# A change to a kernel

A Trainium2 kernel in Tile. Each change is traced through the code before it is run; then its result is given, and at the end why.

## The inputs

From the reference program:

~~~python
D_MODEL = 1024
BATCH = 1
SEQ = 256
DEPTH = 2
N_MIXERS = 4
GROUP_WIDTH = D_MODEL // N_MIXERS
HEAD_DIM = 64
N_GROUP_HEADS = GROUP_WIDTH // HEAD_DIM
D_FF = 4 * D_MODEL
N_MOD = 6
RMS_EPS = 1e-6
NEG_INF = -1e30
ROPE_THETA = 500000.0
ROPE_DIM = HEAD_DIM // 4
CONV_WIDTH = 3
CMP_BLOCK = 32
CMP_STRIDE = 16
CMP_HIDDEN = 2 * HEAD_DIM
SLC_BLOCK = 64
N_SLC = 16
N_INIT_BLOCKS = 1
N_LOCAL_BLOCKS = 2
FORCE_BONUS = 1e4
WINDOW = 512
Q_BLOCK = 128
N_BRANCH = 3
GLA_DK = HEAD_DIM // 2
GLA_DV = HEAD_DIM
GLA_RANK = 16
GLA_TAU = 16.0
GLA_CHUNK = 64
GMLP_CHUNK = 128
GMLP_DIM = GROUP_WIDTH // N_GROUP_HEADS
SPLIT_SIZES = (
    GROUP_WIDTH, GROUP_WIDTH, GROUP_WIDTH,
    GROUP_WIDTH, 2 * N_BRANCH * HEAD_DIM, N_BRANCH * N_GROUP_HEADS,
    N_GROUP_HEADS * GLA_DK, N_GROUP_HEADS * GLA_DK,
    N_GROUP_HEADS * GLA_DV, N_GROUP_HEADS * GLA_DV, GLA_RANK,
    GROUP_WIDTH, GROUP_WIDTH,
)
D_IN_PROJ = sum(SPLIT_SIZES)
N_EVEN = (DEPTH + 1) // 2
N_ODD = DEPTH // 2
def setup_inputs(seed=0):
    out = dict(first_inputs(seed))
    for name, value in second_inputs(seed + 1).items():
        if name != "x":
            out[name + "_2"] = value
    return out
def setup_inputs(seed=0):
    import zlib
    import numpy as np
    out = dict(_drawn_inputs(seed))
    spreads = {}
    factors = {'cmp_pos': 3.625,
     'gdn_a_log_2': 4.105,
     'gdn_dt_bias_2': 3.112,
     'gdn_norm_2': 6.528,
     'sb_q_norm_2': 8.0,
     'sb_k_norm_2': 8.0}
    for name, (base, spread) in spreads.items():
        noise = np.random.default_rng([zlib.crc32(name.encode()), seed]).standard_normal(out[name].shape)
        drawn = base * np.exp(spread * noise) if base else spread * noise
        out[name] = __import__('jax').numpy.asarray(drawn.astype(out[name].dtype))
    for name, factor in factors.items():
        out[name] = (out[name] * factor).astype(out[name].dtype)
    return out
~~~

## The kernel

This version passes the check below. Parts that the changes do not touch are left out, as marked.

~~~python
from contextlib import ExitStack
import numpy as np
import concourse.bass as bass
import concourse.tile as tile
from concourse import mybir
from concourse._compat import with_exitstack
F32 = mybir.dt.float32
F32R = mybir.dt.float32r
BF16 = mybir.dt.bfloat16
I32 = mybir.dt.int32
AF = mybir.ActivationFunctionType
ALU = mybir.AluOpType
AX = mybir.AxisListType
D = 1024
S = 256
KD = 8
EPS = 1e-6
NEG = -1e30
HYB_PER = 22
TWO_PI = 2.0 * np.pi
def _consts():
    p = np.arange(128)
    r, c = p[:, None], p[None, :]
    same = (r // 64) == (c // 64)
# ... lines 25 to 57 left out
    first = {k: np.ascontiguousarray(v, dtype=np.float32).reshape(128, -1) for k, v in out.items()}
    out = {}
    out["negtri"] = np.where(r >= c, -1.0, 0.0)
    out["strict"] = r < c
    for lv in range(6):
        b = 1 << lv
        m = (r // (2 * b) == c // (2 * b)) & (r // b % 2 == 0) & (c // b % 2 == 1)
        out[f"mt{lv}"] = m
        if lv == 0:
            out["m0"] = m.T
    out["mneg_st"] = np.where(r >= c, NEG, 0.0)
# ... lines 69 to 73 left out
    out["rsin"] = np.sin(ang.astype(np.float32))
    dt = t[None, :] - p[:, None]
    for h in range(4):
        lg = np.log1p(-(2.0 ** (-5.0 - h)))
        out[f"dec{h}"] = np.where(dt >= 0, np.exp(np.maximum(dt, 0) * lg), 0.0) / 16.0
    second = {k: np.ascontiguousarray(v, dtype=np.float32).reshape(128, -1) for k, v in out.items()}
    return first, second
def _lay(d):
    off, o = {}, 0
    for k, v in d.items():
        off[k] = (o, v.shape[1])
        o += v.shape[1]
    return off, o, np.concatenate(list(d.values()), axis=1)
_C1, _C2 = _consts()
_OFF1, _N1, _ARR1 = _lay(_C1)
_OFF2, _N2, _ARR2 = _lay(_C2)
LATER = 100
ORDER1 = (6, 7, 4, 5, 0, 1, 2, 3)
PACE = (0.0, 0.0, 0.0)
FILL = (2.5, 2.5, 2.5)
W_BUFS, MW_BUFS, HL_BUFS, U_BUFS, H_BUFS = 4, 4, 3, 35, 34
class Prog:
    def __init__(self, ctx, tc, t, stop=99):
        self.tc, self.nc, self.t, self.stop = tc, tc.nc, t, stop
        P = bass.MemoryType.PSUM
        self.cst = ctx.enter_context(tc.tile_pool(name="cst", bufs=1))
        self.wp = ctx.enter_context(tc.tile_pool(name="wp", bufs=W_BUFS))
        self.mwp = ctx.enter_context(tc.tile_pool(name="mwp", bufs=MW_BUFS))
        self.hlp = ctx.enter_context(tc.tile_pool(name="hlp", bufs=HL_BUFS))
        self.up = ctx.enter_context(tc.tile_pool(name="up", bufs=1))
        self.sp = ctx.enter_context(tc.tile_pool(name="sp", bufs=1))
        self.psA = ctx.enter_context(tc.tile_pool(name="psA", bufs=2, space=P))
        self.psM = ctx.enter_context(tc.tile_pool(name="psM", bufs=1, space=P))
        self.psX = ctx.enter_context(tc.tile_pool(name="psX", bufs=3, space=P))
        self.n = 0
        self.queue, self.pace, self.due = [], 0.0, 0.0
    def nm(self, s):
        self.n += 1
        return f"{s}{self.n}"
    def U(self, *shape, dt=F32, s="u"):
        if int(np.prod(shape)) <= 260:
            return self.up.tile([128, *shape], dt, name=self.nm(s), tag="h", bufs=H_BUFS)
        return self.up.tile([128, *shape], dt, name=self.nm(s), tag="u", bufs=U_BUFS)
    def C(self, *shape, dt=F32, s="c", p=128):
        return self.cst.tile([p, *shape], dt, name=self.nm(s))
    def V(self, *shape, dt=F32, s="v", bufs=8):
        return self.sp.tile([128, *shape], dt, name=self.nm(s), tag=f"v{int(np.prod(shape))}", bufs=bufs)
    def A(self, *shape):
        return self.psA.tile([128, *shape], F32, name=self.nm("pa"), tag="pa")
    def X(self, *shape):
        return self.psX.tile([128, *shape], F32, name=self.nm("px"), tag="px")
    def O(self, *shape):
        return self.psX.tile([128, *shape], F32, name=self.nm("po"), tag="po", bufs=2)
    def c1(self, k):
        o, n = _OFF1[k]
        return self.con1[:, o:o + n]
    def c2(self, k):
        return self.con2[k]
    def load2(self, *groups):
        self.con2 = {}
        for g in groups:
            o = _OFF2[g[0]][0]
            n = sum(_OFF2[k][1] for k in g)
            c = self.U(n, s="con")
            self.nc.gpsimd.dma_start(c, self.t["const2"][:, o:o + n])
            for k in g:
                self.con2[k] = c[:, _OFF2[k][0] - o:_OFF2[k][0] - o + _OFF2[k][1]]
    def act(self, out, in_, func, **kw):
        return self.nc.scalar.activation(out=out, in_=in_, func=func, **kw)
    def copy(self, out, in_):
        return self.nc.scalar.copy(out, in_)
    def tt(self, out, a, b, op, e=None):
        return (e or self.nc.vector).tensor_tensor(out=out, in0=a, in1=b, op=op)
    def mul(self, out, a, b):
        return self.tt(out, a, b, ALU.mult)
    def add(self, out, a, b):
        return self.tt(out, a, b, ALU.add)
    def sub(self, out, a, b):
        return self.tt(out, a, b, ALU.subtract)
    def ts(self, out, a, s1, op0, s2=None, op1=None, e=None):
        kw = {} if op1 is None else {"op1": op1}
        return (e or self.nc.vector).tensor_scalar(out=out, in0=a, scalar1=s1, scalar2=s2, op0=op0, **kw)
    def stt(self, out, a, s, b, op0, op1, e=None):
        return (e or self.nc.vector).scalar_tensor_tensor(out=out, in0=a, scalar=s, in1=b, op0=op0, op1=op1)
    def mm(self, out, lhsT, rhs, start=True, stop=True):
        return self.nc.tensor.matmul(out, lhsT=lhsT, rhs=rhs, start=start, stop=stop, skip_group_check=True)
    def tr(self, out, in_):
        return self.nc.tensor.transpose(out, in_, self.c1("ident"))
    def zero(self, t):
        self.nc.gpsimd.memset(t, 0.0)
        return t
    def bc(self, a, k):
        return a[:, None, :].to_broadcast([128, k, a.shape[-1]])
    def rsqrt(self, out, in_, scale, eps=None):
        self.act(out, in_, AF.Ln, scale=scale, bias=self.eps)
        self.act(out, out, AF.Exp, scale=-0.5)
    def sigmoid(self, out, in_):
        self.ts(out, in_, -40.0, ALU.max)
        self.act(out, out, AF.Exp, scale=-1.0)
        self.act(out, out, AF.Ln, bias=1.0)
        self.act(out, out, AF.Exp, scale=-1.0)
    def split(self, src, hi, lo):
        self.copy(hi, src)
        self.sub(lo, src, hi.bitcast(F32))
    def load(self, ap, n):
        w = self.wp.tile([128, 2048], F32, name=self.nm("w"), tag="w")
        ins = self.nc.sync.dma_start(w[:, :n], ap)
        self.due += self.pace
        self.last_load = ins
        while self.due >= 1.0:
            self.due -= 1.0
            self.mod_step()
        return w[:, :n]
    def mod_step(self):
        if self.queue:
            with self.tc.issue_after(getattr(self.last_load, "ins", self.last_load)), self.later(LATER):
                if next(self.queue[0], 0) == 0:
                    self.queue.pop(0)
    def load_split(self, ap, nk, n):
        w = self.load(ap, nk * n)
        parts = []
        hk = (nk + 1) // 2
        for a, b in ((0, hk), (hk, nk)):
            h = self.hlp.tile([128, 1024], F32R, name=self.nm("wh"), tag="wh")
            l = self.hlp.tile([128, 1024], F32R, name=self.nm("wl"), tag="wl")
            c = slice(0, (b - a) * n)
            self.split(w[:, a * n:b * n], h[:, c], l[:, c])
            parts += [(h[:, k * n:k * n + n], l[:, k * n:k * n + n]) for k in range(b - a)]
        return parts
    def mm3(self, out, wh, wl, xh, xl, first, last):
        self.mm(out, wh, xh, first, False)
        self.mm(out, wh, xl, False, False)
        self.mm(out, wl, xh, False, last)
    def chunk_a(self, ap, nk, nt, xs, order=None):
        w = self.load_split(ap, nk, nt * 128)
        ps = self.A(nt, S)
        order = order or range(nk)
        for i, k in enumerate(order):
            for n in range(nt):
                c = slice(n * 128, (n + 1) * 128)
                self.mm3(ps[:, n], w[k][0][:, c], w[k][1][:, c], *xs[k], i == 0 and n == 0, i == nk - 1 and n == nt - 1)
        return ps
    def deep_a(self, aps, nk, xs):
        ps = self.A(S)
        for i, ap in enumerate(aps):
            w = self.load_split(ap, nk, 128)
            for k in range(nk):
                self.mm3(ps, *w[k], *xs[i * nk + k], i + k == 0,
                         i == len(aps) - 1 and k == nk - 1)
        return ps
    def chunk_b(self, aps, nk, nc_, xs):
        ps = [self.A(nc_) for _ in range(2)]
        for i, ap in enumerate(aps):
# ... lines 227 to 236 left out
    def silu_c(self, ap):
        c = self.V(KD)
        self.nc.gpsimd.dma_start(c, ap)
        s = self.V(KD)
        self.sigmoid(s, c)
        self.mul(c, c, s)
        rep = self.C(KD, 32)
        self.copy(rep, c[:, :, None].to_broadcast([128, KD, 32]))
        return rep
    def mod(self, crep, wap, v, bias, out):
        ps = self.psM.tile([128, 512], F32, name=self.nm("pm"), tag="pm")
        for k in range(KD):
            w = self.mwp.tile([128, 1024], F32, name=self.nm("mw"), tag="mw")
# ... lines 250 to 253 left out
            if k < KD - 1:
                yield 1
        row = self.V(512, s="row", bufs=2)
        self.copy(row, ps)
        ab = self.V(2, KD, s="ab")
        for k in range(2):
# ... lines 260 to 263 left out
        self.add(ab[:, 0], ab[:, 0], ab[:, 1])
        self.add(out, ab[:, 0], bias)
    def sums(self, parts, src, **kw):
        q = self.U(S, s="sq")
        self.act(q, src, AF.Square, **kw)
        self.running(parts, q)
    def running(self, parts, q):
        if len(parts) == 2:
            self.add(parts[0], parts[0], parts[1])
            parts.pop()
        parts.append(q)
    def psum_of(self, accs):
        ps = self.X(S)
        for i, a in enumerate(accs):
            self.mm(ps, self.ones, a, i == 0, i == len(accs) - 1)
        return ps
    def rstd(self, accs, n):
        ps = self.psum_of(accs)
        r = self.U(S, s="rstd")
        self.rsqrt(r, ps, 1.0 / n)
        return r
    def norm_mod(self, r, scale, shift):
        hs = []
        for c in range(4):
            x = self.x[:, 2 * c:2 * c + 2]
            h = self.U(2, S, s="h")
            self.mul(h, x, self.bc(r, 2))
            for j in range(2):
                k = 2 * c + j
                self.act(h[:, j], h[:, j], AF.Identity, scale=scale[:, k:k + 1], bias=shift[:, k:k + 1])
            hi = self.U(2, S, dt=F32R, s="hh")
            lo = self.U(2, S, dt=F32R, s="hl")
            self.split(h, hi, lo)
            hs += [(hi[:, j], lo[:, j]) for j in range(2)]
        return hs
    def split_u(self, src):
        hi = self.U(2, S, dt=F32R, s="oh")
        lo = self.U(2, S, dt=F32R, s="ol")
        self.split(src, hi, lo)
        return [(hi[:, j], lo[:, j]) for j in range(2)]
    def start(self):
        nc, t = self.nc, self.t
        self.con1 = self.C(_N1, s="con1")
        nc.sync.dma_start(self.con1, t["const1"])
        self.x = self.C(KD, S, s="x")
        nc.sync.dma_start(self.x, t["x"])
        self.eps = self.C(1, s="eps")
        nc.vector.memset(self.eps, EPS)
        self.ones = self.C(128, s="ones")
        nc.vector.memset(self.ones, 1.0)
        self.identb = self.C(128, dt=BF16, s="identb")
        nc.vector.tensor_copy(self.identb, self.c1("ident"))
        self.mqk = self.C(128, dt=BF16, s="mqk")
        nc.vector.tensor_copy(self.mqk, self.c1("mneg_qk"))
    def rope_tables(self):
        nc = self.nc
        pi = self.U(S, dt=I32, s="pos")
        nc.gpsimd.dma_start(pi, self.t["pos"])
        pf = self.U(S, s="posf")
        nc.vector.tensor_copy(pf, pi)
        self.rc = self.C(2, S, s="rope")
        a = self.U(2, S, s="ang")
        self.ts(a[:, 1], pf, self.c1("invf"), ALU.mult)
        self.ts(a[:, 0], a[:, 1], float(np.pi / 2), ALU.add)
        k = self.U(2, S, s="angk")
        self.ts(k, a, float(1.0 / TWO_PI), ALU.mult)
        self.ts(k, k, 12582912.0, ALU.add)
        self.ts(k, k, -12582912.0, ALU.add)
        c1 = np.float32(6.28125)
        c2 = np.float32(TWO_PI - 6.28125)
        c2 = np.frombuffer((np.frombuffer(c2.tobytes(), np.uint32) & np.uint32(0xFFFFF000)).tobytes(), np.float32)[0]
        c3 = float(TWO_PI - float(c1) - float(c2))
        for cc in (float(c1), float(c2), c3):
            self.stt(a, k, -cc, a, ALU.mult, ALU.add)
        lim = 3.1415925
        self.ts(a, a, lim, ALU.min, -lim, ALU.max)
        self.act(self.rc, a, AF.Sin)
        self.rcos, self.rsin = self.rc[:, 0], self.rc[:, 1]
    def weave(self, fill, *gens):
        gens = list(gens)
        due = 0.0
        while gens:
            gens = [g for g in gens if next(g, 0) is None]
            due += fill
            while due >= 1.0:
                due -= 1.0
                self.mod_step()
    def vec(self, ap, n, tag):
        v = self.sp.tile([128, n], F32, name=self.nm("vec"), tag=tag, bufs=2)
        self.nc.gpsimd.dma_start(v, ap)
        return v
    def block1_vecs(self, l):
        t = self.t
        v = {}
        vec = self.vec(t["vec1"][l], 94, "vec1")
        o = 0
        for k, n in (("norm", 32), ("bmod", 48), ("conv", 6), ("gain", 8)):
            v[k] = vec[:, o:o + n]
            o += n
        return v
    def mods(self, blk, l, which, v):
        w = self.t[f"wmod{blk}"][l]
        if "m" not in v:
            v["done"] = set()
            v["m"] = self.sp.tile([128, 6, KD], F32, name=self.nm("mods"), tag="mods", bufs=2)
            v["s"] = self.sp.tile([128, 6, KD], F32, name=self.nm("modsc"), tag="modsc", bufs=2)
# ... lines 370 to 380 left out
    def mod_of(self, v, i, kind="m"):
        while i not in v["done"]:
            if next(self.queue[0], 0) == 0:
                self.queue.pop(0)
        return v[kind][:, i]
    def drain(self):
        while self.queue:
            for _ in self.queue.pop(0):
                pass
    def zeros1(self):
        z = {}
        for k, sh in (("kz0", (2, S)), ("kz1", (2, S)), ("z0", (16, 32)), ("z1", (16, 32)), ("Kbd", (2, 128)),
                      ("Vbd", (256,)), ("pc", (2, 128)), ("lrT", (S,)), ("w2b", (128,)),
                      ("qz0", (4, 128)), ("qz1", (4, 128)), ("kdz", (4, 128)), ("qiz", (4, 128))):
            z[k] = self.zero(self.U(*sh, s=k))
        self.nc.gpsimd.memset(z["lrT"][:17], 1.0)
        return z
    def mixer1(self, l, v, hs, z):
        R = {}
        self.mix_out = [None] * 8
        self.weave(FILL[l], self.proj1(l, hs, R), self.nsa(l, R, z, v), self.gla(l, R, z, v), self.gmlp(l, R, v),
                   self.conv3(R, v))
# ... lines 403 to 421 left out
        ps = self.chunk_a(wi[6], 8, 2, hs)
# ... lines 423 to 445 left out
    def group(self, m, o, v):
        acc = self.U(2, S)
        self.act(acc, o, AF.Square)
        r = self.rstd([acc[:, 0], acc[:, 1]], 256)
        for j in range(2):
            self.stt(o[:, j], o[:, j], v["gain"][:, 2 * m + j:2 * m + j + 1], r, ALU.mult, ALU.mult)
        self.mix_out[2 * m:2 * m + 2] = self.split_u(o)
    def nsa(self, l, R, z, v):
        nc, t = self.nc, self.t
        while "tm" not in R:
            yield
        q, kw, tm = R["q"], R["kw"], R["tm"]
        gates = [tm[tt][0][:, 0:12] for tt in range(2)]
        vsw = [[tm[tt][0][:, 28 + 64 * b:92 + 64 * b] for b in range(2)] for tt in range(2)]
        kr = kw[:, 0]
        pr = self.X(2, S)
        self.mm(pr, self.c1("rot"), q)
        pk = self.X(S)
        self.mm(pk, self.c1("rot"), kr)
        qr = self.U(2, S, s="qr")
        t1 = self.U(2, S)
        self.mul(t1, pr, self.bc(self.rsin, 2))
        self.mul(qr, q, self.bc(self.rcos, 2))
        self.add(qr, qr, t1)
        t2 = self.U(2, S)
        self.mul(t2[:, 0], pk, self.rsin)
# ... lines 472 to 475 left out
        self.mm(psw, self.c1("swap"), krr)
        self.copy(z["kz0"][0:64, 0], krr[0:64])
        nc.vector.tensor_copy(z["kz1"][64:128, 1], krr[64:128])
        self.copy(z["kz0"][64:128, 1], psw[64:128])
        nc.vector.tensor_copy(z["kz1"][0:64, 0], psw[0:64])
        yield
        g = self.V(2, 12, s="gate")
        for tt in range(2):
            self.ts(g[:, tt], gates[tt], -40.0, ALU.max)
        self.act(g, g, AF.Exp, scale=-1.0)
        self.ts(g, g, 1.0, ALU.add)
        nc.vector.reciprocal(out=g, in_=g)
        g3 = g.rearrange("p t (h b) -> p t h b", b=3)
        po = self.O(2, S)
        n = 0
        comp = self.nsa_cmp(l, q, kw, z, g3, R)
        next(comp)
        yield
        for tt in range(2):
            nk = tt + 1
            for p in range(2):
                for b in range(2):
                    ps = self.X(2, nk * 128)
                    self.mm(ps, qr[:, p, tt * 128:(tt + 1) * 128], z[f"kz{b}"][:, :, 0:nk * 128], True, False)
                    self.mm(ps[:, :, tt * 128:nk * 128], self.identb, self.bc(self.mqk, 2), False, True)
                    m = self.V(2, s="m2", bufs=16)
                    nc.vector.tensor_reduce(out=m, in_=ps, axis=AX.X, op=ALU.max)
                    self.ts(m, m, -0.125, ALU.mult)
                    pe = self.U(2, nk * 128)
                    sm = self.V(2, s="s2", bufs=16)
                    for h in range(2):
                        self.act(pe[:, h], ps[:, h], AF.Exp, scale=0.125, bias=m[:, h:h + 1], accum_out=sm[:, h:h + 1])
                    nc.vector.reciprocal(out=sm, in_=sm)
                    self.mul(sm, sm, g3[:, tt, 2 * p:2 * p + 2, 1 + b])
                    for h in range(2):
                        self.ts(pe[:, h], pe[:, h], sm[:, h:h + 1], ALU.mult)
                    pt = self.X(nk, 2, 128)
                    for st in range(nk):
                        for h in range(2):
                            self.tr(pt[:, st, h], pe[:, h, st * 128:(st + 1) * 128])
                    pts = self.U(nk, 2, 128)
                    if b:
                        self.copy(pts, pt)
                    else:
                        nc.vector.tensor_copy(pts, pt)
                    for st in range(nk):
                        for h in range(2):
                            self.mm(po[64 * h:64 * h + 64, p, tt * 128:(tt + 1) * 128], vsw[st][b],
                                    pts[:, st, h], n == 0 and st == 0, False)
                    n += 1
                    next(comp, 0)
                    yield
        for _ in comp:
            yield
        for p in range(2):
            for tt in range(2):
                self.mm(po[:, p, tt * 128:(tt + 1) * 128], z["Vbd"][:, 128 * p:128 * p + 128], R["pcT"][:, tt],
                        False, p == 1 and tt == 1)
        o = self.U(2, S, s="nsa")
        self.copy(o, po)
        self.group(1, o, v)
    def nsa_cmp(self, l, q, kw, z, g3, R):
        nc, t = self.nc, self.t
        w1 = [self.load(t["cw1"][l, j], 2048).rearrange("p (a n) -> p a n", a=16) for j in range(2)]
        cw = self.sp.tile([128, 224], F32, name=self.nm("cw"), tag="cw", bufs=1)
# ... lines 541 to 543 left out
        for j in range(2):
            pos = cw[:, 192 + 16 * j:208 + 16 * j]
            for par in range(2):
                rows = slice(64 * par, 64 * par + 64)
                src = kw[:, 1] if par == j else psc
                win = bass.AP(tensor=src.tensor, offset=src[rows].offset + par,
                              ap=[list(src[rows].ap[0]), [2, 16], [16, 15]])
                self.add(z[f"z{j}"][rows, :, 0:15], win, pos[rows, :, None].to_broadcast([64, 16, 15]))
        yield
        pre = self.X(128)
# ... lines 554 to 559 left out
        pres = self.U(128)
        self.copy(pres, pre)
        ph = self.X(256)
        self.mm(ph, pres, self.c1("sel"))
# ... lines 564 to 580 left out
        for tt in range(2):
# ... lines 582 to 586 left out
        for tt in range(2):
# ... lines 588 to 594 left out
        sm = self.V(8, s="sm")
        nc.vector.tensor_reduce(out=sm, in_=ce, axis=AX.X, op=ALU.add)
        nc.vector.reciprocal(out=sm, in_=sm)
        self.mul(sm.rearrange("p (t h) -> p t h", t=2), sm.rearrange("p (t h) -> p t h", t=2), g3[:, :, :, 0])
        for tt in range(2):
# ... lines 600 to 604 left out
        for tt in range(2):
# ... lines 606 to 608 left out
    def gla(self, l, R, z, gv):
# ... lines 610 to 616 left out
        lv = [self.U(256, s="lv") for _ in range(2)]
        for tt in range(2):
# ... lines 619 to 621 left out
        for tt in range(2):
            self.tr(pl[0:16, tt * 128:(tt + 1) * 128], lr[tt])
        self.copy(z["lrT"][0:16, :], pl[0:16, :])
        px = self.X(2, 128)
        for tt in range(2):
# ... lines 627 to 629 left out
        self.act(a, a, AF.Exp, scale=-1.0)
        self.act(a, a, AF.Ln, bias=1.0)
        la = self.U(2, 128)
        self.stt(la, px, 0.0, a, ALU.min, ALU.subtract)
        yield
        pb = self.X(S)
        for tt in range(2):
            self.mm(pb[:, tt * 128:(tt + 1) * 128], la[:, tt], self.c1("tri16"))
        b = self.U(4, 64, s="b")
        self.copy(b.rearrange("p n t -> p (n t)"), pb)
        d1 = self.U(4, 64)
        d4 = self.U(4, 64)
        self.sub(d1, b, b[:, :, 32:33].to_broadcast([128, 4, 64]))
        self.sub(d4, b[:, :, 63:64].to_broadcast([128, 4, 64]), b)
        e1, e2, e3 = self.U(4, 64), self.U(4, 64), self.U(4, 64)
        self.act(e2, d1, AF.Exp, scale=-1.0)
        self.act(e1, d1, AF.Exp)
        self.act(e3, b, AF.Exp)
        self.act(d4, d4, AF.Exp)
        sc = 32.0 ** -0.5
        yield
        while "lqk" not in R:
            yield
        lqk = R["lqk"]
# ... lines 654 to 657 left out
        for tt in range(2):
            for h in range(4):
                rows = slice(32 * h, 32 * h + 32)
                cols = slice(tt * 128, tt * 128 + 128)
                self.stt(z[f"qz{tt}"][rows, h], qf[rows, cols], sc, f(e1)[rows, cols], ALU.mult, ALU.mult)
        for n in range(4):
            cols = slice(n * 64, n * 64 + 64)
            o = (n % 2) * 64
            self.stt(z["qiz"][:, n, o:o + 64], qf[:, cols], sc, e3[:, n], ALU.mult, ALU.mult)
        yield
        kd = self.U(S)
        self.mul(kd, kf, f(d4))
        pkd = self.X(2, 128)
        for tt in range(2):
            self.tr(pkd[:, tt], kd[:, tt * 128:(tt + 1) * 128])
        for n in range(3):
            rows = slice((n % 2) * 64, (n % 2) * 64 + 64)
            self.copy(z["kdz"][rows, n], pkd[rows, n // 2])
        po = self.O(2, S)
        state = None
        first = True
        sts = []
        for n in range(3):
            pkv = self.X(256)
            self.mm(pkv, z["kdz"][:, n], lv[n // 2])
            s = self.U(256, s="st")
            self.mul(s, pkv, self.c1("bd"))
            if state is not None:
                self.stt(s, state, e3[:, n, 63:64], s, ALU.mult, ALU.add)
            state = s
            sts.append(s)
            yield
        for tt in range(2):
            pa = self.X(4, 128)
            self.mm(pa, ke[:, tt * 128:(tt + 1) * 128], z[f"qz{tt}"])
            at = self.U(4, 128, s="at")
            self.mul(at, pa, self.bc(self.c1("tri"), 4))
            for h in range(4):
                p, o = h // 2, 64 * (h % 2)
                self.mm(po[o:o + 64, p, tt * 128:(tt + 1) * 128], lv[tt][:, 64 * h:64 * h + 64], at[:, h],
                        tt == 0 and h < 2, False)
            yield
        for n in range(1, 4):
            for p in range(2):
                self.mm(po[:, p, (n // 2) * 128:(n // 2) * 128 + 128], sts[n - 1][:, 128 * p:128 * p + 128],
                        z["qiz"][:, n], False, n == 3 and p == 1)
        sq = self.U(2, S)
        self.act(sq, po, AF.Square)
        pn = self.X(2, S)
        self.mm(pn, self.c1("blk64"), sq)
        r = self.U(2, S)
        self.rsqrt(r, pn, 1.0 / 64)
        while "lg" not in R:
            yield
        lg = R["lg"]
        sg = self.U(2, S)
        self.sigmoid(sg, lg)
        self.mul(lg, lg, sg)
        self.mul(r, r, po)
        self.mul(r, r, lg)
        self.group(2, r, gv)
    def gmlp(self, l, R, v):
        nc, t = self.nc, self.t
        while "lg" not in R:
            yield
        tm = R["tm"]
        ws = self.U(4, 128, s="ws")
        nc.gpsimd.dma_start(ws, t["ws"][l])
        wb = self.U(2, 128, s="wb")
        nc.gpsimd.dma_start(wb, t["gb"][l])
        self.mul(ws, ws, self.bc(self.c1("triu"), 4))
        pm = self.O(2, S)
        for tt in range(2):
            yield
            mv = tm[tt][1][:, 78:334].rearrange("p (g c) -> p g c", g=4)
            s1 = self.V(4, s="ln1")
            nc.vector.tensor_reduce(out=s1, in_=mv, axis=AX.X, op=ALU.add)
            self.ts(s1, s1, 1.0 / 64, ALU.mult)
            vn = self.U(4, 64, s="vn")
            self.sub(vn, mv, s1[:, :, None].to_broadcast([128, 4, 64]))
            sq = self.U(4, 64)
            self.act(sq, vn, AF.Square)
            s2 = self.V(4, s="ln2")
            nc.vector.tensor_reduce(out=s2, in_=sq, axis=AX.X, op=ALU.add)
            self.rsqrt(s2, s2, 1.0 / 64)
            self.mul(vn, vn, s2[:, :, None].to_broadcast([128, 4, 64]))
            for g in range(4):
                o = 64 * (g % 2)
                self.mm(pm[o:o + 64, g // 2, tt * 128:(tt + 1) * 128], vn[:, g], ws[:, g],
                        tt == 0 and g < 2, tt == 1 and g > 1)
        o = self.U(2, S, s="gm")
        pv = pm.rearrange("p a (n t) -> p a n t", n=2)
        ov = o.rearrange("p a (n t) -> p a n t", n=2)
        self.add(ov, pv, wb[:, :, None, :].to_broadcast([128, 2, 2, 128]))
        while "mu" not in R:
            yield
        self.mul(o, o, R["mu"])
        self.group(3, o, v)
    def layer1(self, l, sx, r):
        t = self.t
        v = self.v1[l]
        hs = self.norm_mod(r, self.mod_of(v, 1, "s"), self.mod_of(v, 0))
        z = self.zeros1()
        self.mixer1(l, v, hs, z)
        sx, r = self.post1(self.tiles2(t["wo1"][l], self.mix_out, ORDER1), self.mod_of(v, 2, "s"), sx)
        hs = self.norm_mod(r, self.mod_of(v, 4, "s"), self.mod_of(v, 3))
        hid = []
        for c in range(16):
            ps = self.chunk_a(t["wup1"][l, c], 8, 2, hs)
            r = self.U(2, S, s="relu")
            self.act(r, ps, AF.Relu)
            self.mul(r, r, r)
            hid += self.split_u(r)
        return self.post1(self.tiles1(t["wdn1"][l], 2, 16, hid), self.mod_of(v, 5, "s"), sx)
    def post1(self, tiles, b, sx):
        ts_, yy, xt, t2 = [None] * KD, [], [], []
        for j, y in tiles:
            t = self.U(S, s="t")
            self.act(t, y, AF.Copy, scale=b[:, j:j + 1])
            ts_[j] = t
            self.sums(yy, y)
# ... lines 779 to 784 left out
        px = self.psum_of(xt)
        u = self.U(S, s="u")
        self.mul(u, r, p2)
        self.stt(u, px, 2.0, u, ALU.mult, ALU.add)
        self.mul(u, u, r)
        new = self.U(S, s="sx")
# ... lines 791 to 810 left out
    def silu_mul(self, out, x, y):
        self.sigmoid(out, x)
        self.mul(out, out, x)
        if y is not None:
            self.mul(out, out, y)
    def conv4(self, ps, w):
# ... lines 817 to 828 left out
        return s
    def unit(self, y, scale):
        sq = self.U(2, S)
        self.act(sq, y, AF.Square)
        ps = self.X(2, S)
        self.mm(ps, self.ones, sq)
        self.rsqrt(sq, ps, 1.0)
        if scale == 1.0:
            self.mul(y, y, sq)
        else:
            self.stt(y, y, scale, sq, ALU.mult, ALU.mult)
        return y
    def hybrid(self, v, hs, out):
        nc = self.nc
        self.load2(("negtri", "strict"), ("mt0", "m0", "mt1", "mt2"), ("mt3", "mt4", "mt5"), ("mneg_st", "mneg_dec"))
        self.mst = self.U(128, dt=BF16, s="mst")
        nc.vector.tensor_copy(self.mst, self.c2("mneg_st"))
        self.mdec = self.U(128, dt=BF16, s="mdec")
        nc.vector.tensor_copy(self.mdec, self.c2("mneg_dec"))
        self.negones = self.U(128, s="negones")
        nc.vector.memset(self.negones, -1.0)
        R = {}
        self.weave(FILL[2], self.proj2(v, hs, R), self.gdn(v, R, out), self.stick(v, R, out))
# ... lines 852 to 883 left out
        self.nc.vector.reciprocal(out=q, in_=q)
# ... lines 885 to 894 left out
    def gdn_gates(self, v, gab):
# ... lines 896 to 898 left out
        for tt in range(2):
            self.add(x[:, tt], gab[tt][0], v["dtb"])
            self.ts(beta[:, tt], gab[tt][1], -40.0, ALU.max)
        self.act(beta, beta, AF.Exp, scale=-1.0)
        self.ts(beta, beta, 1.0, ALU.add)
        nc.vector.reciprocal(out=beta, in_=beta)
        l = self.V(2, 4, s="gl")
        self.act(l, x, AF.Abs)
        self.act(l, l, AF.Exp, scale=-1.0)
# ... lines 908 to 912 left out
        for tt in range(2):
# ... lines 914 to 918 left out
        G = self.V(2, 4, s="G")
# ... lines 920 to 928 left out
    def gdn(self, v, R, out):
# ... lines 930 to 937 left out
        st = {}
        for hp in range(2):
# ... lines 940 to 943 left out
            for tt in range(2):
# ... lines 945 to 962 left out
                L = self.U(2, 128, s="L")
                self.mul(L, pk[:, 0], b2(gt["beta"][:, tt, hh]))
                self.mul(L, L, pd)
                AT = self.U(2, 128, s="AT")
# ... lines 967 to 970 left out
                T = self.U(2, 128, s="T")
                X = self.U(2, 128, s="X")
# ... lines 973 to 981 left out
        for lv in range(1, 6):
            for g in st.values():
# ... lines 984 to 986 left out
                Q = self.U(2, 128, s="Q")
# ... lines 988 to 991 left out
                X = self.U(2, 128, s="X")
                if lv < 5:
                    for h in range(2):
                        self.mm(p3[:, 1, h], Q[:, h], g["T"][:, h], False, h == 1)
                    T = self.U(2, 128, s="T")
# ... lines 997 to 1015 left out
        for tt in range(2):
# ... lines 1017 to 1062 left out
            yield
    def gdn_side(self, gt, R, st):
        b2 = lambda a: a[:, :, None].to_broadcast([128, 2, 128])
        for hp in range(2):
            kn, vv = R["k", hp], R["v", hp]
            hh = slice(2 * hp, 2 * hp + 2)
            for tt in range(2):
                c = slice(tt * 128, tt * 128 + 128)
                g = st[hp, tt]
                pt = self.X(2, 2, 128)
                for h in range(2):
                    self.tr(pt[:, 0, h], kn[:, h, c])
                    self.tr(pt[:, 1, h], vv[:, h, c])
                g["Rw"] = self.U(2, 128, s="Rw")
                self.mul(g["Rw"], pt[:, 0], b2(gt["cw"][:, tt, hh]))
                g["Rv"] = self.U(2, 128, s="Rv")
                self.mul(g["Rv"], pt[:, 1], b2(gt["beta"][:, tt, hh]))
                g["kd"] = self.U(2, 128, s="kd")
                self.mul(g["kd"], pt[:, 0], b2(gt["es"][:, tt, hh]))
    def stick(self, v, R, out):
        nc = self.nc
        gq = self.V(1, s="gq8")
        self.ts(gq, v["gq"], 0.125, ALU.mult)
        for c in range(2):
            while ("sk", c) not in R:
                yield
            qz, ks = [], []
            for kind in ("sq", "sk"):
# ... lines 1091 to 1095 left out
                self.rsqrt(sq, ps, 1.0 / 64)
                if kind == "sq":
                    for j in range(2):
                        z = self.zero(self.U(2, S, s="sqz"))
                        for h in range(2):
                            r = slice(64 * h, 64 * h + 64)
                            self.stt(z[r, h], s[r, j], gq[r], sq[r, j], ALU.mult, ALU.mult)
                        qz.append(z)
                else:
                    self.stt(s, s, v["gk"], sq, ALU.mult, ALU.mult)
                    ks = [s[:, 0], s[:, 1]]
            yield
            po = self.O(2, S)
            for j in range(2):
                for h in range(2):
                    hd = 4 * c + 2 * j + h
                    val = [R["sv"][tt][hd // 4][:, 4 + 64 * (hd % 4):68 + 64 * (hd % 4)] for tt in range(2)]
                    z = self.A(384)
                    zd = z.rearrange("p (a n) -> p a n", n=128)[:, 0:3:2]
                    self.mm(z[:, 0:256], ks[j][:, 0:128], qz[j][:, h], True, False)
                    self.mm(z[:, 256:384], ks[j][:, 128:256], qz[j][:, h, 128:256], False, False)
                    e = self.U(384)
                    ed = e.rearrange("p (a n) -> p a n", n=128)[:, 0:3:2]
                    self.ts(e, z, 40.0, ALU.min)
                    self.act(e, e, AF.Exp)
                    self.act(e, e, AF.Ln, bias=1.0)
                    self.tt(e, e, z, ALU.max)
                    self.mul(ed, ed, self.bc(self.c2("strict"), 2))
                    self.mm(z, self.c2("negtri"), e, False, False)
                    self.mm(z[:, 128:256], self.negones, e[:, 256:384], False, False)
                    self.mm(zd, self.identb, self.bc(self.mst, 2), False, True)
                    a = self.U(384)
                    self.act(a, z, AF.Exp)
                    r = slice(64 * h, 64 * h + 64)
                    self.mm(po[r, j], val[0], a[:, 0:256], j == 0, False)
                    self.mm(po[r, j, 128:256], val[1], a[:, 256:384], False, j == 1)
                    yield
            out[4 + 2 * c:6 + 2 * c] = self.split_u(po)
    def retention(self, v, hs, out):
        nc, t = self.nc, self.t
        self.load2(("rcos", "rsin"), ("dec0", "dec1"), ("dec2", "dec3"))
        for h in range(4):
            w = t["rwin"][h]
            qk = []
            for i in range(2):
                ps = self.chunk_a(w[i], 8, 2, hs)
                t1 = self.U(2, S)
                self.mul(t1, ps, self.bc(self.c2("rcos"), 2))
                t2 = self.U(2, S)
                self.mul(t2, ps, self.bc(self.c2("rsin"), 2))
                r = self.U(2, S, s="rqk")
                self.sub(r[:, 0], t1[:, 0], t2[:, 1])
                self.add(r[:, 1], t1[:, 1], t2[:, 0])
                qk.append(r)
            q, k = qk
            vt = [self.U(512, s="rv") for _ in range(2)]
            for i in range(2):
                ps = self.chunk_b([w[2 + i]], 8, 256, hs)
                for tt in range(2):
                    self.copy(vt[tt][:, 256 * i:256 * i + 256], ps[tt])
            s = self.X(384)
            for j in range(2):
                self.mm(s[:, 0:256], k[:, j, 0:128], q[:, j], j == 0, j == 1)
            for j in range(2):
                self.mm(s[:, 256:384], k[:, j, 128:256], q[:, j, 128:256], j == 0, j == 1)
            sT = self.U(384, s="rs")
            dec = self.c2(f"dec{h}")
            self.mul(sT[:, 0:256], s[:, 0:256], dec)
            self.mul(sT[:, 256:384], s[:, 256:384], dec[:, 0:128])
            po = [self.X(2, S) for _ in range(2)]
            for e in range(4):
                c = slice(128 * e, 128 * e + 128)
                self.mm(po[e // 2][:, e % 2], vt[0][:, c], sT[:, 0:256], e % 2 == 0, False)
                self.mm(po[e // 2][:, e % 2, 128:256], vt[1][:, c], sT[:, 256:384], False, e % 2 == 1)
            sq = [self.U(2, S) for _ in range(2)]
            for i in range(2):
                self.act(sq[i], po[i], AF.Square)
            self.add(sq[0], sq[0], sq[1])
            r = self.rstd([sq[0][:, 0], sq[0][:, 1]], 512)
            for i in range(2):
                o = self.U(2, S)
                self.mul(o, po[i], self.bc(r, 2))
                g = self.U(2, S)
                self.silu_mul(g, self.chunk_a(w[4 + i], 8, 2, hs), o)
                out += self.split_u(g)
    def post2(self, tiles, gt):
        sq = []
        for j, y in tiles:
            self.stt(self.x[:, j], y, gt[:, j:j + 1], self.x[:, j], ALU.mult, ALU.add)
            self.sums(sq, self.x[:, j])
        return self.rstd(sq, D)
    def tiles2(self, w, xs, order):
        for c in range(4):
            ps = self.chunk_a(w[c], 8, 2, xs, order)
            for n in range(2):
                yield 2 * c + n, ps[:, n]
    def tiles1(self, w, nl, nk, xs):
        for j in range(KD):
            yield j, self.deep_a([w[j, i] for i in range(nl)], nk, xs)
    def layer2(self, l, r):
        t = self.t
        v = self.v2[l]
        hs = self.norm_mod(r, self.mod_of(v, 1, "s"), self.mod_of(v, 0))
        os_ = [None] * 8 if l == 0 else []
        if l == 0:
            self.hybrid(v, hs, os_)
            r = self.post2(self.tiles2(t["hwo"], os_, (4, 5, 6, 7, 0, 1, 2, 3)), self.mod_of(v, 2))
        else:
            self.retention(v, hs, os_)
            r = self.post2(self.tiles1(t["rwo"][:, None], 1, 16, os_), self.mod_of(v, 2))
        hs = self.norm_mod(r, self.mod_of(v, 4, "s"), self.mod_of(v, 3))
# ... lines 1207 to 1214 left out
    def later(self, n):
        return self.tc.high_priority(offset=-n)
# ... lines 1217 to 1228 left out
        for _ in self.mods(1, 0, (1, 0), self.v1[0]):
# ... lines 1230 to 1259 left out
@with_exitstack
def stacked_kernel(ctx: ExitStack, tc: tile.TileContext, t, stop=99):
    Prog(ctx, tc, t, stop).run()
def _rows(w):
    return w.reshape(128, 8, -1)
def _dcols(w):
    return w.reshape(*w.shape[:-1], 128, 8).swapaxes(-1, -2).reshape(w.shape)
def _chunks(w3, n):
    p, k, N = w3.shape
    return w3.reshape(p, k, N // n, n).transpose(2, 0, 1, 3).reshape(N // n, p, k * n)
# ... lines 1270 to 1340 left out
def kernel(**inputs):
# ... lines 1342 to 1345 left out
    t = {k[3:]: nc.dram_tensor(k, v.shape, mybir.dt.from_np(v.dtype), kind="ExternalInput").ap()
         for k, v in arrays.items()}
    t["out"] = nc.dram_tensor("out_0_dram", (128, 8, 256), F32, kind="ExternalOutput").ap()
# ... lines 1349 to 1354 left out
~~~

## The check

Each version is built for the chip and then run in the instruction-level simulator with its race detector on. The run must end, and the outputs must be finite and agree with the reference within bounds. A version can fail by a data race, a semaphore race, a deadlock, NaN or inf, wrong values, a read of memory that it has not written, or a refusal by the build. The simulator fills memory that was never written with NaN and refuses most reads of bytes that still belong to an earlier tile. Tile gives a tile its slot at its first write; tiles of one tag take their slots in the order in which the code first writes them, while other ready work may be reordered; a deadlock over slots is found when the kernel is built. The race detector takes semaphore waits and drains, with what follows from them, as order. Queue order serves between TensorE's matmuls and transposes, except in the row-tile case below; on another engine it does not order a compute instruction's write after an earlier compute instruction's read, whatever the distance. It also counts as data races, when nothing orders them, two engines on one PSUM bank and 32-partition quadrant, reads included; two matmuls from different row tiles of one tiling mode into one bank and quadrant; and two Pool instructions in which different Q7 cores both read or both write the same 16 partitions, the cores being counted from each operand's start partition. A wait on an engine's compute instruction covers its earlier compute instructions. Most reads of SBUF or PSUM bytes last written under another tensor's name are refused, padding included.

## Change 1, to the kernel above

~~~diff
--- before.py
+++ after.py
@@ -104,7 +104,7 @@
         self.sp = ctx.enter_context(tc.tile_pool(name="sp", bufs=1))
         self.psA = ctx.enter_context(tc.tile_pool(name="psA", bufs=2, space=P))
         self.psM = ctx.enter_context(tc.tile_pool(name="psM", bufs=1, space=P))
-        self.psX = ctx.enter_context(tc.tile_pool(name="psX", bufs=3, space=P))
+        self.psX = ctx.enter_context(tc.tile_pool(name="psX", bufs=2, space=P))
         self.n = 0
         self.queue, self.pace, self.due = [], 0.0, 0.0
     def nm(self, s):
@@ -122,8 +122,10 @@
         return self.psA.tile([128, *shape], F32, name=self.nm("pa"), tag="pa")
     def X(self, *shape):
         return self.psX.tile([128, *shape], F32, name=self.nm("px"), tag="px")
+    def Y(self, *shape):
+        return self.psX.tile([128, *shape], F32, name=self.nm("py"), tag="py")
     def O(self, *shape):
-        return self.psX.tile([128, *shape], F32, name=self.nm("po"), tag="po", bufs=2)
+        return self.psX.tile([128, *shape], F32, name=self.nm("po"), tag="po", bufs=1)
     def c1(self, k):
         o, n = _OFF1[k]
         return self.con1[:, o:o + n]
@@ -285,16 +287,15 @@
     def norm_mod(self, r, scale, shift):
         hs = []
         for c in range(4):
-            x = self.x[:, 2 * c:2 * c + 2]
             h = self.U(2, S, s="h")
-            self.mul(h, x, self.bc(r, 2))
+            hi = self.U(2, S, dt=F32R, s="hh")
+            lo = self.U(2, S, dt=F32R, s="hl")
             for j in range(2):
                 k = 2 * c + j
-                self.act(h[:, j], h[:, j], AF.Identity, scale=scale[:, k:k + 1], bias=shift[:, k:k + 1])
-            hi = self.U(2, S, dt=F32R, s="hh")
-            lo = self.U(2, S, dt=F32R, s="hl")
-            self.split(h, hi, lo)
-            hs += [(hi[:, j], lo[:, j]) for j in range(2)]
+                self.stt(h[:, j], self.x[:, k], scale[:, k:k + 1], r, ALU.mult, ALU.mult)
+                self.act(hi[:, j], h[:, j], AF.Identity, bias=shift[:, k:k + 1])
+                self.stt(lo[:, j], h[:, j], shift[:, k:k + 1], hi[:, j].bitcast(F32), ALU.add, ALU.subtract)
+                hs.append((hi[:, j], lo[:, j]))
         return hs
     def split_u(self, src):
         hi = self.U(2, S, dt=F32R, s="oh")
@@ -491,40 +492,41 @@
         comp = self.nsa_cmp(l, q, kw, z, g3, R)
         next(comp)
         yield
-        for tt in range(2):
-            nk = tt + 1
-            for p in range(2):
-                for b in range(2):
-                    ps = self.X(2, nk * 128)
-                    self.mm(ps, qr[:, p, tt * 128:(tt + 1) * 128], z[f"kz{b}"][:, :, 0:nk * 128], True, False)
-                    self.mm(ps[:, :, tt * 128:nk * 128], self.identb, self.bc(self.mqk, 2), False, True)
-                    m = self.V(2, s="m2", bufs=16)
-                    nc.vector.tensor_reduce(out=m, in_=ps, axis=AX.X, op=ALU.max)
-                    self.ts(m, m, -0.125, ALU.mult)
-                    pe = self.U(2, nk * 128)
-                    sm = self.V(2, s="s2", bufs=16)
-                    for h in range(2):
-                        self.act(pe[:, h], ps[:, h], AF.Exp, scale=0.125, bias=m[:, h:h + 1], accum_out=sm[:, h:h + 1])
-                    nc.vector.reciprocal(out=sm, in_=sm)
-                    self.mul(sm, sm, g3[:, tt, 2 * p:2 * p + 2, 1 + b])
-                    for h in range(2):
-                        self.ts(pe[:, h], pe[:, h], sm[:, h:h + 1], ALU.mult)
-                    pt = self.X(nk, 2, 128)
-                    for st in range(nk):
-                        for h in range(2):
-                            self.tr(pt[:, st, h], pe[:, h, st * 128:(st + 1) * 128])
-                    pts = self.U(nk, 2, 128)
-                    if b:
-                        self.copy(pts, pt)
-                    else:
-                        nc.vector.tensor_copy(pts, pt)
-                    for st in range(nk):
-                        for h in range(2):
-                            self.mm(po[64 * h:64 * h + 64, p, tt * 128:(tt + 1) * 128], vsw[st][b],
-                                    pts[:, st, h], n == 0 and st == 0, False)
-                    n += 1
-                    next(comp, 0)
-                    yield
+        for tt, ps_, b in ((0, (0, 1), 0), (0, (0, 1), 1), (1, (0,), 0), (1, (0,), 1), (1, (1,), 0), (1, (1,), 1)):
+            nk, nh = tt + 1, 2 * len(ps_)
+            rows = slice(tt * 128, tt * 128 + 128)
+            ps = self.Y(nh, nk * 128)
+            for i, p in enumerate(ps_):
+                self.mm(ps[:, 2 * i:2 * i + 2], qr[:, p, rows], z[f"kz{b}"][:, :, 0:nk * 128], i == 0, False)
+            self.mm(ps[:, :, tt * 128:nk * 128], self.identb, self.bc(self.mqk, nh), False, True)
+            m = self.V(nh, s="m2", bufs=8)
+            nc.vector.tensor_reduce(out=m, in_=ps, axis=AX.X, op=ALU.max)
+            self.ts(m, m, -0.125, ALU.mult)
+            pe = self.U(nh, nk * 128)
+            sm = self.V(nh, s="s2", bufs=8)
+            for h in range(nh):
+                self.act(pe[:, h], ps[:, h], AF.Exp, scale=0.125, bias=m[:, h:h + 1], accum_out=sm[:, h:h + 1])
+            nc.vector.reciprocal(out=sm, in_=sm)
+            h0 = 2 * ps_[0]
+            self.mul(sm, sm, g3[:, tt, h0:h0 + nh, 1 + b])
+            self.mul(pe, pe, sm[:, :, None].to_broadcast([128, nh, nk * 128]))
+            pt = ps.rearrange("p h (k n) -> p h k n", k=nk)
+            for h in range(nh):
+                for st in range(nk):
+                    self.tr(pt[:, h, st], pe[:, h, st * 128:(st + 1) * 128])
+            pts = self.U(nh, nk, 128)
+            if b:
+                self.copy(pts, pt)
+            else:
+                nc.vector.tensor_copy(pts, pt)
+            for h in range(nh):
+                for st in range(nk):
+                    hd = h0 + h
+                    self.mm(po[64 * (hd % 2):64 * (hd % 2) + 64, hd // 2, rows], vsw[st][b], pts[:, h, st],
+                            n == 0 and h < 2 and st == 0, False)
+            n += 1
+            next(comp, 0)
+            yield
         for _ in comp:
             yield
         for p in range(2):
@@ -673,9 +675,7 @@
         for n in range(3):
             rows = slice((n % 2) * 64, (n % 2) * 64 + 64)
             self.copy(z["kdz"][rows, n], pkd[rows, n // 2])
-        po = self.O(2, S)
         state = None
-        first = True
         sts = []
         for n in range(3):
             pkv = self.X(256)
@@ -687,16 +687,20 @@
             state = s
             sts.append(s)
             yield
+        ats = []
         for tt in range(2):
             pa = self.X(4, 128)
             self.mm(pa, ke[:, tt * 128:(tt + 1) * 128], z[f"qz{tt}"])
             at = self.U(4, 128, s="at")
             self.mul(at, pa, self.bc(self.c1("tri"), 4))
+            ats.append(at)
+            yield
+        po = self.X(2, S)
+        for tt in range(2):
             for h in range(4):
                 p, o = h // 2, 64 * (h % 2)
-                self.mm(po[o:o + 64, p, tt * 128:(tt + 1) * 128], lv[tt][:, 64 * h:64 * h + 64], at[:, h],
+                self.mm(po[o:o + 64, p, tt * 128:(tt + 1) * 128], lv[tt][:, 64 * h:64 * h + 64], ats[tt][:, h],
                         tt == 0 and h < 2, False)
-            yield
         for n in range(1, 4):
             for p in range(2):
                 self.mm(po[:, p, (n // 2) * 128:(n // 2) * 128 + 128], sts[n - 1][:, 128 * p:128 * p + 128],
@@ -726,7 +730,7 @@
         wb = self.U(2, 128, s="wb")
         nc.gpsimd.dma_start(wb, t["gb"][l])
         self.mul(ws, ws, self.bc(self.c1("triu"), 4))
-        pm = self.O(2, S)
+        vns = []
         for tt in range(2):
             yield
             mv = tm[tt][1][:, 78:334].rearrange("p (g c) -> p g c", g=4)
@@ -741,16 +745,19 @@
             nc.vector.tensor_reduce(out=s2, in_=sq, axis=AX.X, op=ALU.add)
             self.rsqrt(s2, s2, 1.0 / 64)
             self.mul(vn, vn, s2[:, :, None].to_broadcast([128, 4, 64]))
+            vns.append(vn)
+        while "mu" not in R:
+            yield
+        pm = self.X(2, S)
+        for tt in range(2):
             for g in range(4):
                 o = 64 * (g % 2)
-                self.mm(pm[o:o + 64, g // 2, tt * 128:(tt + 1) * 128], vn[:, g], ws[:, g],
+                self.mm(pm[o:o + 64, g // 2, tt * 128:(tt + 1) * 128], vns[tt][:, g], ws[:, g],
                         tt == 0 and g < 2, tt == 1 and g > 1)
         o = self.U(2, S, s="gm")
         pv = pm.rearrange("p a (n t) -> p a n t", n=2)
         ov = o.rearrange("p a (n t) -> p a n t", n=2)
         self.add(ov, pv, wb[:, :, None, :].to_broadcast([128, 2, 2, 128]))
-        while "mu" not in R:
-            yield
         self.mul(o, o, R["mu"])
         self.group(3, o, v)
     def layer1(self, l, sx, r):
@@ -1105,8 +1112,10 @@
                     self.stt(s, s, v["gk"], sq, ALU.mult, ALU.mult)
                     ks = [s[:, 0], s[:, 1]]
             yield
-            po = self.O(2, S)
+            hi = self.U(2, S, dt=F32R, s="oh")
+            lo = self.U(2, S, dt=F32R, s="ol")
             for j in range(2):
+                as_, vals = [], []
                 for h in range(2):
                     hd = 4 * c + 2 * j + h
                     val = [R["sv"][tt][hd // 4][:, 4 + 64 * (hd % 4):68 + 64 * (hd % 4)] for tt in range(2)]
@@ -1126,11 +1135,16 @@
                     self.mm(zd, self.identb, self.bc(self.mst, 2), False, True)
                     a = self.U(384)
                     self.act(a, z, AF.Exp)
+                    as_.append(a)
+                    vals.append(val)
+                    yield
+                po = self.Y(S)
+                for h in range(2):
                     r = slice(64 * h, 64 * h + 64)
-                    self.mm(po[r, j], val[0], a[:, 0:256], j == 0, False)
-                    self.mm(po[r, j, 128:256], val[1], a[:, 256:384], False, j == 1)
-                    yield
-            out[4 + 2 * c:6 + 2 * c] = self.split_u(po)
+                    self.mm(po[r], vals[h][0], as_[h][:, 0:256], True, False)
+                    self.mm(po[r, 128:256], vals[h][1], as_[h][:, 256:384], False, True)
+                self.split(po, hi[:, j], lo[:, j])
+                out[4 + 2 * c + j] = (hi[:, j], lo[:, j])
     def retention(self, v, hs, out):
         nc, t = self.nc, self.t
         self.load2(("rcos", "rsin"), ("dec0", "dec1"), ("dec2", "dec3"))
@@ -1162,7 +1176,7 @@
             dec = self.c2(f"dec{h}")
             self.mul(sT[:, 0:256], s[:, 0:256], dec)
             self.mul(sT[:, 256:384], s[:, 256:384], dec[:, 0:128])
-            po = [self.X(2, S) for _ in range(2)]
+            po = [self.Y(2, S) for _ in range(2)]
             for e in range(4):
                 c = slice(128 * e, 128 * e + 128)
                 self.mm(po[e // 2][:, e % 2], vt[0][:, c], sT[:, 0:256], e % 2 == 0, False)
~~~

### Trace

1. The diff, hunk by hunk.
 - `psX` goes from `bufs=3` to 2. A new tag `py` also takes 2, and `po` goes from 2 slots to 1.
 - `norm_mod`: the scale moves into a vector `stt`, ACT writes `hi`, and a second `stt` writes `lo`.
 - `nsa`: six trips replace eight. `ps` is a `py` tile, `pt` is a view of it, and the `m`/`sm` tags become `v4`/`v2` with `bufs=8`.
 - `gla`: `po` moves to `px` and is written after both `at` tiles exist.
 - `gmlp`: `pm` moves to `px`, after the wait for `mu`.
 - `stick`: `po` is `Y(S)` for each `j`, with `hi`/`lo` written by halves.
 - `retention`: the pair `po` moves to `py`.

2. PSUM space. Before: `psA` 2, `psM` 1, `px` 3, `po` 2, which is 8 banks. After: 2 + 1 + 2 (`px`) + 2 (`py`) + 1 (`po`) = 8. The largest tiles, `Y(nh, nk*128)` at 4×128 or 2×256, are 512 fp32, which is one 2 KiB bank. The space fits exactly.

3. `norm_mod`. The old value was `scale*(x*r)+shift`; the new one is `(x*scale)*r`, with the shift added later. Only rounding differs. ACT computes h+shift and rounds to F32R in `hi[:, j]`. DVE then computes `(h+shift)-hi`, so the residual matches `hi`. All operands are SBUF, start at partition 0 and have shape [128,256]. `scale[:, k:k+1]` is a [128,1] scalar, used that way by the old ACT. The `bitcast` on a slice also occurs in `load_split`. Both halves of `hi` and `lo` are written before `hs` is used. The allocation order h, hi, lo is kept.

4. `nsa` scores, first trip (0,(0,1),0). nk=1, nh=4. With i=0, `ps[:, 0:2]` gets start True, which clears the bank's bits. With i=1, `ps[:, 2:4]` has start False; do these columns add to stale data? Their bits were just cleared on all four quadrants, so the matmul overwrites. The mask matmul covers `ps[:, :, 0:128]`, 512 columns, against `bc(mqk,4)`, and adds. On trip (1,(0,),0), nk=2 and nh=2: one score matmul of 512 columns, then the mask on columns 128:256 of each head. The last trip has the same form with p=1. The values agree.

5. Head indices. Head index h in `ps` is head 2p+h. `h0 = 2*ps_[0]` gives 0, 0, 0, 0, 2, 2. The gate slice `g3[:, tt, h0:h0+nh, 1+b]` has shape [128,nh], equal to `sm`. The output slot `64*(hd%2)`, `hd//2` reproduces the old `64*h`, `p`. The broadcast multiply of `pe` is an ordinary two-input SBUF vector instruction.

6. `pt` over `ps`. Could a transpose overwrite scores still being read? The reduce and the exps read `ps`. Each transpose reads `pe`, which comes after the exps and the normalisation. Both views name one tile, so its access history gives the write-after-read waits. All nh×nk blocks are rewritten, 512 columns, before the copy to `pts`. The Trainium skill's PSUM page says `first_mm` clears bits and not data, and nothing accumulates among these transposes. Each `pts[:, h, st]` matches its transpose indices.

7. `nsa` accumulation into `po`. Start is True on trip 0 for hd=0 (rows 0-63) and hd=1 (rows 64-127). That clears the bank on quadrants 0-1 and 2-3. Heads 2 and 3 on trip 0 are False and land on clear bits. Trip 1 (b=1) adds. The first writes to columns 128:256 overwrite, and later ones add. The closing `Vbd` matmuls accumulate over all partitions. No second start hits this bank.

8. Statistics tags. `V(4,...,bufs=8)` shares `v4` with `gmlp`'s `V(4)` tiles at the default 8, so the counts agree. `v2` takes `bufs=8`; no other printed call names that tag with another count. Each trip uses two tiles, and none outlives its trip.

9. `gla`. `po` first writes with tt=0, h=0 and h=1 starting, the old flags. `ats[tt][:, h]` replaces `at[:, h]`, and no start is repeated. The question is slots: `po` holds one `px` bank while `pn` takes the other and while `while "lg" not in R: yield` runs. `pn` is freed by `rsqrt`. During the wait the other generators have one bank. In `nsa`, `pr` and `pk` are allocated together, but `self.mul(t1, pr, ...)` needs only `pr`, so `pr` can free before `pk` is written. Printed `psw` reads follow likewise, `pkv` and `pa` are used one at a time, and `group` takes one. `po`'s last read, `self.mul(r, r, po)`, precedes `group`'s own `X`. `proj1`, parts of `nsa_cmp` and `conv3` are left out, so nothing more is claimed for them.

10. `gmlp`. `vns` keeps two 256-element `h` tiles across the wait for `mu`. `pm` is written, read once by `self.add`, then released before `group`. Flags: tt=0 with g=0 and 1 start on separate halves; the rest overwrite clear columns. `R["mu"]` comes from `proj1`, which does not wait on `gmlp` in any printed line.

11. `stick`. For each `j`, `Y(S)` gets start True at h=0 on rows 0-63 and at h=1 on rows 64-127. Does the second start wipe the first group's bits? They lie in different quadrants, and the zero region covers only the quadrants written, so no. The follow-up on columns 128:256 adds. `split` reads PSUM once per instruction: ACT copies, then DVE subtracts with `hi` from SBUF. DVE needs `hi`, so the two engines do not read that bank together. `out[4+2*c+j]` fills 4..7 for c, j in 0..1, the indices of the old slice. `as_` and `vals` are emptied per `j`; two `a` tiles live together, a small rise.

12. `retention`. Two `py` tiles stay live until `self.mul(o, po[i], ...)`. `s` and `rstd` use `px`, the chunks use `pa`. The next h waits for releases that need no `py`, so no cycle arises.

13. Slots of `u` (35) and `h` (34). `pe` and `pts` for tt=0 move from `h` to `u`, but the tt=1 trips already used `u` for both. `ats` keeps one more `u` tile alive at a time. The total live set cannot be formed, since `proj1`, `conv3` and parts of `gla` are left out.

14. The users of `X` and `O` in `gdn`, which shares `px`, are left out, so whether it needs three `X` tiles or two `O` tiles at once is not settled here. In the printed code, only `nsa` still calls `O`, one tile per layer.

15. Weighing. Values, flags, quadrants and tile reuse all close on printed lines. What remains is a slot cycle in `px` (3 to 2) or in `po` through unseen `gdn` lines, a deadlock at build if it exists. The riskiest new access is the transpose into `ps`, closed by its read of `pe`, which depends on the exps, and by the shared tile. The forecast is a pass, with deadlock as the main alternative.

Verdict before the run: it passes the check (chance of passing: 75 in 100).

### Result

The version passed the check.

## Why change 1 passed

A near version deadlocked:

~~~text
DeadlockException: Deadlock detected!
Tile px2230_13330 (needed by I-13331, InstMatmult from kernel.py::161) is waiting for a slot of tag 'px' of pool 'psX' (bufs=2); all of that tag's slots are held by px2226_13315, px2227_13316.
Tile pa2257_13490 (needed by I-13491, InstMatmult from kernel.py::161) is waiting for a slot of tag 'pa' of pool 'psA' (bufs=2); all of that tag's slots are held by pa2239_13349, pa2249_13421.
Tile w2306_13842 (needed by I-13843, InstDMACopy from kernel.py::182) is waiting for a slot of tag 'w' of pool 'wp' (bufs=4); all of that tag's slots are held by w2261_13546, w2274_13616, w2281_13678, w2296_13770.
[cut]
~~~

From that version to this one:

~~~diff
--- before.py
+++ after.py
@@ -1177,5 +1177,5 @@
             self.mul(sT[:, 0:256], s[:, 0:256], dec)
             self.mul(sT[:, 256:384], s[:, 256:384], dec[:, 0:128])
-            po = [self.X(2, S) for _ in range(2)]
+            po = [self.Y(2, S) for _ in range(2)]
             for e in range(4):
                 c = slice(128 * e, 128 * e + 128)
~~~

The place that could most easily break is `retention`, where `px` falls from three slots to two. Each head holds both `po` tiles from the matmuls until `self.mul(o, po[i], self.bc(r, 2))`. That multiply needs `r`, and `r = self.rstd(...)` goes through `psum_of`, which takes `ps = self.X(S)`. In the near version `po = [self.X(2, S) for _ in range(2)]` put both tiles in `px`. With `bufs=2` they fill the tag, the `rstd` tile has no slot, and neither `po` can be released before `rstd` is computed: a cycle.

The message fits: px2230 is needed by an InstMatmult while px2226 and px2227, two consecutively numbered tiles, hold all of `px`. `nm` numbers tiles in the order of their creation: the two `po` tiles are 2226 and 2227, the two `sq` tiles take 2228 and 2229, and px2230 is the `psum_of` tile. For px2230 the message itself names only line 161, inside the helper `mm`. The waits on `pa` and `w` are likely work queued behind it.

`po = [self.Y(2, S) for _ in range(2)]` moves the pair to `py`, which has its own two slots. Then `s` and the `rstd` tile find `px` free, the multiplies run, and both `py` slots return before the next head. In the kernel before the change, three `px` slots left one for `rstd`. The slot rule comes from the code's `bufs` and the message.

On a chip. No chip run of this version is shown, and a pass in the simulator leaves that open.

The trace in hindsight. The forecast was right. Step 12 decided it: it puts the two live tiles in `py` and `s` and `rstd` in `px`, and finds no cycle. It did not say that the same pair in `px` would deadlock. Step 15 named the transpose into `ps` as the riskiest access and placed the remaining slot risk in "unseen `gdn` lines", whereas the near version's cycle lies in printed `retention` lines. Step 13 says `ats` "keeps one more `u` tile alive at a time"; recounted, two 512-element `at` tiles live together where one did, so it stands. Steps 9, 10, 13 and 14 left doubts on left-out lines; the pass settles that no slot deadlock arises there in the build.

To carry over. When a change lowers the slot count of a PSUM tag, list for each block the tiles of that tag held together, and add any tile of the same tag that a helper must take before those can be released.
